# A change to a kernel

A Trainium2 kernel in Tile. Each change is traced through the code before it is run; then its result is given, and at the end why.

## The inputs

From the reference program:

~~~python
D_MODEL = 2048
BATCH = 1
SEQ = 128
DEPTH = 1
DEC_BATCH = 1
DEC_SEQ = 256
PAST_LEN = 128
GRID_W = 64
MLSTM_WIDTH = D_MODEL // 2
N_HEADS = 8
HEAD_DIM = MLSTM_WIDTH // N_HEADS
POOL_WIDTH = D_MODEL - MLSTM_WIDTH
POOL_WINDOWS = (2, 4, 8, 16)
N_POOL_GROUPS = len(POOL_WINDOWS)
POOL_GROUP_DIM = POOL_WIDTH // N_POOL_GROUPS
N_GATES = 4
PROJ_WIDTH = 4 * MLSTM_WIDTH + N_GATES * N_HEADS + POOL_WIDTH
D_FF = 4 * D_MODEL
CHUNK = 128
N_MOD = 6
EPS = 1e-6
kernel_name = "hymba_mlstm_pool_flow_step"
_drawn_inputs = setup_inputs
def setup_inputs(seed: int = 0) -> dict:
    key = jax.random.key(seed)
    ks = jax.random.split(key, 20)
    nrm = jax.random.normal
    f32 = jnp.float32
    x_prompt = nrm(ks[0], (BATCH, SEQ, D_MODEL), f32)
    x_sample = nrm(ks[1], (DEC_BATCH, DEC_SEQ, D_MODEL), f32)
    c = nrm(ks[2], (DEC_BATCH, D_MODEL), f32)
    state_C = 0.5 * nrm(ks[3], (DEC_BATCH, DEPTH, 2, N_HEADS, HEAD_DIM, HEAD_DIM), f32)
    state_n = 0.5 * nrm(ks[4], (DEC_BATCH, DEPTH, 2, N_HEADS, HEAD_DIM), f32)
    state_m = 0.5 * nrm(ks[5], (DEC_BATCH, DEPTH, 2, N_HEADS), f32)
    c_ctx = nrm(ks[6], (D_MODEL,), f32)
    w_in = nrm(ks[7], (DEPTH, D_MODEL, PROJ_WIDTH), f32) * D_MODEL ** -0.5
    ib = 0.1 * nrm(ks[8], (DEPTH, 2, N_HEADS), f32)
    fb = jnp.linspace(3.0, 6.0, N_HEADS, dtype=f32) + 0.1 * nrm(ks[9], (DEPTH, 2, N_HEADS), f32)
    gate_bias = jnp.stack([ib[:, 0], fb[:, 0], ib[:, 1], fb[:, 1]], axis=1)
    mlstm_norm_w = 1.0 + 0.1 * nrm(ks[10], (DEPTH, MLSTM_WIDTH), f32)
    pool_w = nrm(ks[11], (DEPTH, N_POOL_GROUPS, POOL_GROUP_DIM, POOL_GROUP_DIM), f32) * POOL_GROUP_DIM ** -0.5
    pool_scale = 1.0 + 0.1 * nrm(ks[12], (DEPTH, POOL_WIDTH), f32)
    w_out = nrm(ks[13], (DEPTH, MLSTM_WIDTH + POOL_WIDTH, D_MODEL), f32) * (MLSTM_WIDTH + POOL_WIDTH) ** -0.5
    ada_w = nrm(ks[14], (DEPTH, D_MODEL, N_MOD * D_MODEL), f32) * (0.5 * D_MODEL ** -0.5)
    ada_b = 0.02 * nrm(ks[15], (DEPTH, N_MOD * D_MODEL), f32)
    norm_w = 1.0 + 0.1 * nrm(ks[16], (DEPTH, 4, D_MODEL), f32)
    w1 = nrm(ks[17], (DEPTH, D_MODEL, D_FF), f32) * D_MODEL ** -0.5
    w2 = nrm(ks[18], (DEPTH, D_FF, D_MODEL), f32) * D_FF ** -0.5
    return {"x_prompt": x_prompt, "x_sample": x_sample, "c": c,
            "state_C": state_C, "state_n": state_n, "state_m": state_m,
            "c_ctx": c_ctx, "w_in": w_in, "gate_bias": gate_bias, "mlstm_norm_w": mlstm_norm_w,
            "pool_w": pool_w, "pool_scale": pool_scale, "w_out": w_out,
            "ada_w": ada_w, "ada_b": ada_b, "norm_w": norm_w, "w1": w1, "w2": w2}
def setup_inputs(seed=0):
    import zlib
    import numpy as np
    out = dict(_drawn_inputs(seed))
    spreads = {}
    factors = {'state_C': 5.431, 'state_n': 8.0, 'state_m': 8.0, 'mlstm_norm_w': 3.875}
    for name, (base, spread) in spreads.items():
        noise = np.random.default_rng([zlib.crc32(name.encode()), seed]).standard_normal(out[name].shape)
        drawn = base * np.exp(spread * noise) if base else spread * noise
        out[name] = __import__('jax').numpy.asarray(drawn.astype(out[name].dtype))
    for name, factor in factors.items():
        out[name] = (out[name] * factor).astype(out[name].dtype)
    return out
~~~

## The kernel

This version passes the check below. Parts that the changes do not touch are left out, as marked.

~~~python
from contextlib import ExitStack
import concourse.bass as bass
import concourse.tile as tile
from concourse import mybir
from concourse._compat import with_exitstack
F32 = mybir.dt.float32
F32R = mybir.dt.float32r
AF = mybir.ActivationFunctionType
ALU = mybir.AluOpType
AX = mybir.AxisListType
P = 128
D = 2048
KT = D // P
NTOK = 384
NH = 8
M = 1024
DFF = 8192
EPS = 1e-6
WINDOWS = (2, 4, 8, 16)
GROUPS = ((0, 128), (128, 384))
C_ID, C_ONE, C_SEL, C_U, C_NU, C_L, C_NL, C_PC, C_PL = 0, 1, 2, 3, 4, 5, 6, 7, 11
N_CST = 15
N_SLOT = 56
N_W = 4
N_ADA = 4
# ... lines 26 to 32 stand in the diff
def hymba_kernel(
    ctx: ExitStack,
    tc: tile.TileContext,
    x_prompt, x_sample, c, state_C, state_n, state_m, c_ctx, w_in, gate_bias, mlstm_norm_w,
    pool_w, pool_scale, w_out, ada_w, ada_b, norm_w, w1, w2, consts,
    y_prompt, y_sample, new_C, new_n, new_m,
):
    nc = tc.nc
    w_in, w_out, w1, w2, ada_w = w_in[0], w_out[0], w1[0], w2[0], ada_w[0]
# ... lines 42 to 54 stand in the diff
    cc = const.tile([P, 2, 16], F32, name="cc")
    vp_scope, pre_scope = ExitStack(), ExitStack()
# ... lines 57 to 62 stand in the diff
    vsb = [vp.tile([P, NH, 129], F32, name=f"v{i}") for i in range(3)]
    gsb = vp.tile([P, 3, 32], F32, name="gsb")
    x_tok = [pre.tile([P, D], F32, tag=f"x{i}", name=f"xtok{i}") for i in range(3)]
    for t, src in zip(x_tok, (x_prompt[0], x_sample[0, 0:128], x_sample[0, 128:256])):
        nc.sync.dma_start(t, src)
    nc.scalar.dma_start(prm[0:96, 1, :], ada_b[0].rearrange("(r p) -> r p", p=P))
    nc.scalar.dma_start(prm[0:64, 0, :], norm_w[0].rearrange("i (k p) -> (i k) p", p=P))
    nc.scalar.dma_start(prm[64:72, 0, :], mlstm_norm_w[0].rearrange("(k p) -> k p", p=P))
    nc.scalar.dma_start(prm[72:80, 0, :], pool_scale[0].rearrange("(k p) -> k p", p=P))
    gbias = const.tile([P, 32], F32, name="gbias")
    nc.gpsimd.dma_start(gbias, gate_bias[0].rearrange("g h -> (g h)").partition_broadcast(P))
    mprev = const.tile([40, 3], F32, name="mprev")
    nc.vector.memset(mprev, 0.0)
    for d in range(2):
        nc.gpsimd.dma_start(mprev[32 * d:32 * d + 8, 1 + d:2 + d], state_m[0, 0, d, :].unsqueeze(1))
    mhalf = const.tile([P, 8], F32, name="mhalf")
    nc.vector.memset(mhalf, -0.5)
    order = ExitStack()
    order.enter_context(tc.manual_schedule(engines={mybir.EngineType.PE, mybir.EngineType.DVE, mybir.EngineType.Activation}))
    cT = const.tile([P, 16, 38], F32, name="cT")
    nc.vector.memset(cT, 0.0)
    sg = const.tile([P, 2, 16], F32, name="sg")
# ... lines 85 to 94 left out
    def load_w(pieces, name, n=1024, after=(), later=None):
        raw = wp.tile([P, 1024], F32, tag="raw", name=f"raw_{name}", bufs=3)
        a = pieces[0][1].shape[1]
        rv = raw[:, 0:n].rearrange("p (a b) -> p a b", a=a)
        for off, src in pieces:
            load_w.ins = nc.sync.dma_start(rv[:, :, off:off + src.shape[2]], src).ins
        hi = wp.tile([P, 1024], F32R, tag="hi", name=f"hi_{name}", bufs=N_W)
        lo = wp.tile([P, 1024], F32R, tag="lo", name=f"lo_{name}", bufs=N_W)
# ... lines 103 to 113 left out
        nc.tensor.matmul(ps, lh, rh, start=start, stop=False)
        nc.tensor.matmul(ps, lh, rl, start=False, stop=False)
# ... lines 116 to 118 left out
    class Feed:
        def __init__(self, gen, rate):
            self.gen, self.rate, self.due = gen, rate, 0.0
        def __call__(self):
            self.due += self.rate
            while self.due >= 1.0:
                self.due -= 1.0
                next(self.gen, None)
        def finish(self):
            for _ in self.gen:
                pass
    def gemm_T(w, cols, xs, n, evac, feeds=(), korder=(0, 1, 2, 3), name="g", hold=None):
        wv = wview(w)
        acc = {}
        for g, c0 in enumerate(cols):
            for o in range(2):
                acc[g, o] = bank(f"acc_{name}_{c0}_{o}")
        for ki, kc in enumerate(korder):
            for g, c0 in enumerate(cols):
                hi, lo = load_w([(0, wv[:, 4 * kc:4 * kc + 4, c0:c0 + 256])], f"{name}_{c0}_{kc}", after=hold(ki, g) if hold else ())
                for k in range(4):
                    xh, xl = xs(4 * kc + k)
                    for o in range(2):
                        mm3(acc[g, o][:, 0:n], hi[:, k, o * P:(o + 1) * P], lo[:, k, o * P:(o + 1) * P],
                            xh[:, 0:n], xl[:, 0:n], ki == 0 and k == 0, ki == 3 and k == 3)
                for f in feeds:
                    f()
        for g, c0 in enumerate(cols):
            for o in range(2):
                evac(c0 // P + o, acc[g, o])
    def split_T(src, name, n=NTOK):
        hi, lo = slot(f"{name}h", F32R), slot(f"{name}l", F32R)
        nc.scalar.activation(hi[:, 0:n], src, AF.Copy)
        nc.vector.tensor_tensor(lo[:, 0:n], src, hi[:, 0:n].bitcast(F32), op=ALU.subtract)
        return hi, lo
    def rstd_cols(out, ss, n, scale):
        nc.vector.tensor_scalar(out, ss, scale, EPS, op0=ALU.mult, op1=ALU.add)
        nc.gpsimd.tensor_tensor(out, out, mhalf[:, 0:n], op=ALU.pow)
    def bcast_row(col, name, ps=None):
        dg = slot(f"dg_{name}")
        dgv = dg[:, 0:NTOK].rearrange("p (i t) -> p i t", t=P)
        nc.vector.tensor_tensor(dgv, ident.unsqueeze(1).to_broadcast([P, 3, P]), col.unsqueeze(2).to_broadcast([P, 3, P]), op=ALU.mult)
        ps = bank(f"bc_{name}") if ps is None else ps
        nc.tensor.matmul(ps[:, 0:NTOK], ones, dg[:, 0:NTOK], start=True, stop=True)
        return ps
    mod = const.tile([P, 6, KT, 2], F32, name="mod")
    aw = ada_w.rearrange("(p j) n -> p j n", j=16)
    def ada_mat(parts, tags=("ada",), raws=None):
        n, nk = len(parts), parts[0][2]
        w, nj = nk * P, 8 // nk
        ps = bank(f"ada_{parts[0][0]}_{parts[0][1]}")
        for b, (i, k0, _) in enumerate(parts):
            c0 = i * D + k0 * P
            for j0 in range(0, 16, nj):
                tag = tags[b % len(tags)]
# ... lines 174 to 180 stand in the diff
                    g = j % 4
                    nc.tensor.matmul(ps[32 * g:32 * g + 32, 0:w], cT[:, j, 6 - 2 * b:38 - 2 * b], raw[:, a, :],
# ... lines 183 to 189 stand in the diff
            nc.tensor.matmul(ps[:, 256 + 8 * k:256 + 8 * k + 2 * n], sb[:, k * P:(k + 1) * P], cst[:, C_SEL, 0:2 * n], start=True, stop=True)
        for b, (i, k0, _) in enumerate(parts):
            ada_finish(i, k0, nk, ps[:, 256:256 + 8 * nk].rearrange("p (k r) -> p k r", r=8)[:, :, 2 * b:2 * b + 2])
        yield
    def ada_finish(i, k0, nk, ps):
        v = mod[:, i, k0:k0 + nk, :]
        nc.vector.tensor_tensor(
            v, ps,
            abias[:, i, k0:k0 + nk].unsqueeze(2).to_broadcast([P, nk, 2]), op=ALU.add)
        if i in (1, 4):
            w = nw[:, i // 2, k0:k0 + nk].unsqueeze(2).to_broadcast([P, nk, 2])
            nc.vector.scalar_tensor_tensor(v, v, 1.0, w, op0=ALU.add, op1=ALU.mult)
        elif i in (2, 5):
            w = nw[:, 1 if i == 2 else 3, k0:k0 + nk].unsqueeze(2).to_broadcast([P, nk, 2])
            nc.vector.tensor_tensor(v, v, w, op=ALU.mult)
    def ada_vec(i, c, n, pool):
# ... lines 206 to 212 stand in the diff
        yield
        for t in range(16 // nj):
            ahead = load(t + 1) if t < 16 // nj - 1 else None
            for a in range(nj):
                for g in range(2):
                    cj = sg[:, g, nj * t + a:nj * t + a + 1]
                    if t == 0 and a == 0:
                        nc.vector.tensor_scalar(acc[:, g, :], raw[:, a, :], cj, None, op0=ALU.mult)
                    else:
                        nc.vector.scalar_tensor_tensor(acc[:, g, :], raw[:, a, :], cj, acc[:, g, :], op0=ALU.mult, op1=ALU.add)
            raw = ahead
            if ahead is not None:
                yield
        yield
        w = n // 2
        nk = w // P
        ps = bank(f"adav_{i}_{c}")
        for h in range(2):
# ... lines 231 to 237 stand in the diff
        for k in range(nk):
            nc.tensor.matmul(pf[:, 4 * k:4 + 4 * k], sb[:, k * P:(k + 1) * P], ident[:, 0:P:32], start=True, stop=True)
        for h in range(2):
            ada_finish(i, c // P + nk * h, nk, pf[:, 0:4 * nk].rearrange("p (k r) -> p k r", r=4)[:, :, 2 * h:2 * h + 2])
        yield
    ksteps = [(k, 2) for k in range(0, KT, 2)]
    NS = len(ksteps)
    def first_ada():
        for k0, nk in ksteps:
            yield from ada_mat([(0, k0, nk), (1, k0, nk)], ("ada", "lo") if k0 == 0 else ("ada",))
    ada0 = first_ada()
    pp = bank("pp")
# ... lines 250 to 252 left out
    nc.vector.tensor_copy(prmT[:, 0:80], pp[:, 96:176])
    ssq = const.tile([P, 3, 2], F32, name="ssq")
    junk = wp.tile([P, 1024], F32, tag="hi", name="junk", bufs=N_W)
    rx = const.tile([P, 3], F32, name="rx")
    for i in (0, 1, 2):
        for q in range(2):
# ... lines 259 to 265 stand in the diff
    def transpose_x(k):
        ps = bank(f"xt_{k}")
        for i in range(3):
            nc.tensor.transpose(ps[:, i * P:(i + 1) * P], x_tok[i][:, k * P:(k + 1) * P], ident)
        t = slot(f"xT{k}")
        if k % 2:
            nc.scalar.activation(t[:, 0:NTOK], ps[:, 0:NTOK], AF.Copy)
        else:
            nc.vector.tensor_copy(t[:, 0:NTOK], ps[:, 0:NTOK])
        xT.append(t)
    for op in X_ORDER:
        if op == "t":
            transpose_x(len(xT))
        elif op == "a":
            next(ada0)
        else:
            nc.vector.tensor_copy(rbc, bcast_row(rx, "rx")[:, 0:NTOK])
# ... lines 283 to 285 left out
    u_sb = [pre.tile([P, M], F32, tag=f"x{i}", name=f"u{i}") for i in range(3)]
# ... lines 287 to 289 left out
    def make_h(s, between=None):
        ts = []
        for k in range(ksteps[s][0], sum(ksteps[s])):
            t, hi, lo = slot(f"hm{k}"), slot(f"hh{k}", F32R), slot(f"hl{k}", F32R)
# ... lines 294 to 296 left out
        for n, (k, t, hi, lo) in enumerate(ts):
# ... lines 298 to 302 left out
            h.append((hi, lo))
        return i1.ins, i2.ins
    def load_chunk(s, ci, after=(), later=None):
        kind, c0, w = chunks[ci]
        ks = slice(ksteps[s][0], sum(ksteps[s]))
        if kind == "u":
            n, pieces = w, [(0, wv_in[:, ks, U0 + c0:U0 + c0 + w])]
        else:
            n, pieces = w * P, [(0, wv_in[:, ks, V0 + c0 * P:V0 + (c0 + w) * P])]
            if c0 == 6:
                pieces.append((n, wv_in[:, ks, 4 * M:4 * M + 32]))
                n += 32
        return load_w(pieces, f"{kind}_{c0}_{s}", ksteps[s][1] * n, after, later) + (n,)
# ... lines 316 to 319 left out
    order.close()
    for k in range(len(xT), KT):
        transpose_x(k)
    for s in range(NS):
        for ci, (kind, c0, w) in enumerate(chunks):
            k0, nk = ksteps[s]
# ... lines 326 to 332 stand in the diff
                for i in range(3):
                    sl = slice(i * P, (i + 1) * P)
                    nc.tensor.matmul(acc[i][:, 0:n], xh[:, sl], hi[:, k, :], start=k == 0, stop=False)
                    nc.tensor.matmul(acc[i][:, 0:n], xh[:, sl], lo[:, k, :], start=False, stop=False)
                    nc.tensor.matmul(acc[i][:, 0:n], xl[:, sl], hi[:, k, :], start=False, stop=k == nk - 1)
            for _ in range(ADA_STEPS[ci]):
# ... lines 339 to 341 left out
            for i in range(3):
                if kind == "u":
                    dst, src = u_sb[i][:, c0:c0 + w], acc[i][:, 0:n]
                else:
                    dst, src = vsb[i][:, c0:c0 + w, 0:128], acc[i][:, 0:w * P].rearrange("p (h e) -> p h e", e=P)
                if s == 0:
                    nc.scalar.activation(dst, src, AF.Copy)
                else:
                    nc.vector.tensor_tensor(dst, src, dst, op=ALU.add)
                if kind == "v" and c0 == 6:
                    nc.vector.tensor_tensor(gsb[:, i, :], acc[i][:, w * P:n], gbias if s == 0 else gsb[:, i, :], op=ALU.add)
    hx = lambda k: h[k]
    mix = [None] * KT
    def pooling():
        for gi in range(4):
            ph = []
            for ct in range(2):
# ... lines 359 to 365 stand in the diff
            for dt_ in range(2):
                ps = bank(f"poolo_{gi}_{dt_}")
                for ct in range(2):
                    s = slice(dt_ * P, (dt_ + 1) * P)
                    mm3(ps[:, 0:NTOK], hi[:, ct, s], lo[:, ct, s], ph[ct][0][:, 0:NTOK], ph[ct][1][:, 0:NTOK], ct == 0, ct == 1)
                ch = 2 * gi + dt_
                t = slot(f"mixp{ch}")
                nc.scalar.activation(t[:, 0:NTOK], ps[:, 0:NTOK], AF.Copy, scale=psc[:, ch:ch + 1])
                mix[8 + ch] = t
            yield
    tokc = ((0, 1, 2), (0, 2, 1))
    last = (127, 0)
    acol = vp.tile([P, 3, 2, 8], F32, name="acol")
    ecol = vp.tile([P, 3, 8, 2], F32, name="ecol")
    gcol = vp.tile([P, 3, 2, 8], F32, name="gcol")
    glast = vp.tile([P, 40], F32, name="glast")
    nT = vp.tile([P, 16], F32, name="nT")
    mrow = vp.tile([104, 3, P], F32R, name="mrow")
    pick = vp.tile([104, 40], F32R, name="pick")
    def gates():
        lf = vp.tile([P, 3, 2, 8], F32, name="lf")
        lt = vp.tile([P, 3, 2, 8], F32, name="lt")
# ... lines 388 to 396 left out
        for i in range(3):
            nc.vector.scalar_tensor_tensor(lf[:, i], fg[:, i], 0.0, lt[:, i], op0=ALU.min, op1=ALU.subtract)
# ... lines 399 to 401 left out
        nc.vector.scalar_tensor_tensor(pick, ident[0:104, 0:40], -1.0, ident[0:104, 64:104], op0=ALU.mult, op1=ALU.subtract)
        yield
        ps_a, ps_b = bank("ps_a"), bank("ps_b")
        tri = ((C_U, C_NU), (C_L, C_NL))
        for i in range(3):
            cols = slice(i * P, (i + 1) * P)
            for part in range(3):
                for d in range(2):
                    r = slice(32 * d, 32 * d + 8)
# ... lines 411 to 419 stand in the diff
            nc.scalar.activation(bS[r], ps_b[r, 0:NTOK].rearrange("p (i t) -> p i t", t=P), AF.Copy)
        mnew = vp.tile([40, 1], F32, name="mnew")
        for s in range(3):
            for d in range(2):
                r, i = slice(32 * d, 32 * d + 8), tokc[d][s]
                src = aS[r, i, :] if d == 0 else aS[r, i, ::-1]
                dst = mS[r, i, :] if d == 0 else mS[r, i, ::-1]
                nc.vector.tensor_tensor_scan(dst, src, src, mprev[r, i:i + 1], op0=ALU.max, op1=ALU.max)
                if s < 2:
                    out = mnew[r] if s == 0 else mprev[r, tokc[d][2]:tokc[d][2] + 1]
                    nc.vector.tensor_tensor(out, bS[r, i, last[d]:last[d] + 1], mS[r, i, last[d]:last[d] + 1], op=ALU.add)
                    if s == 0:
                        nc.gpsimd.dma_start(new_m[0, 0, d, :].unsqueeze(1), mnew[r])
        nc.scalar.activation(mrow, mS, AF.Copy)
        for d in range(2):
            r = slice(32 * d, 32 * d + 8)
            nc.vector.tensor_tensor(mrow[64 + 32 * d:72 + 32 * d], mS[r], mrow[r].bitcast(F32), op=ALU.subtract)
        for i in (1, 2):
            nc.scalar.activation(gS[0:40, i, :], mS[0:40, i, :], AF.Exp, scale=-1.0, bias=mprev[:, i:i + 1])
        nc.vector.tensor_tensor(bS[0:40], bS[0:40], mS[0:40], op=ALU.add)
        nc.scalar.activation(bS[0:40], bS[0:40], AF.Exp, scale=-1.0)
        gd = vp.tile([40, 40], F32, name="gd")
        for d, cols in ((0, slice(0, 32)), (1, slice(32, 40))):
            nc.vector.tensor_scalar(gd[:, cols], ident[0:40, cols], gS[0:40, 1 + d, last[d]:last[d] + 1], None, op0=ALU.mult)
        yield
        for src, dst in ((aS, acol), (bS, ecol), (gS, gcol)):
# ... lines 446 to 453 left out
        ps = bank("ps_n0")
# ... lines 455 to 472 left out
    def attention(hp):
# ... lines 474 to 481 left out
        ws4 = att.tile([P, 4, 2], F32, tag="ws", name=f"ws_{hp}")
# ... lines 483 to 508 left out
        def weighted(i, d, sp):
            ws = ws4[:, steps.index((i, d))]
# ... lines 511 to 526 left out
        def outputs(i):
            hs = att.tile([P, 2, P], F32, tag="hs", name=f"hs_{hp}_{i}", bufs=3)
# ... lines 529 to 612 left out
    att = att_scope.enter_context(tc.tile_pool(name="att", bufs=2))
# ... lines 614 to 634 left out
    ps = bank("ps_nout")
# ... lines 636 to 644 left out
    def accumulate_sq(src, acc, first, name):
        if first:
            nc.scalar.activation(acc[:, 0:NTOK], src, AF.Square)
        else:
            t = slot(f"sq_{name}")
            nc.scalar.activation(t[:, 0:NTOK], src, AF.Square)
            nc.gpsimd.tensor_tensor(acc[:, 0:NTOK], acc[:, 0:NTOK], t[:, 0:NTOK], op=ALU.add)
    def evac_mo(t, ps):
        if t < KT - 2:
            accumulate_sq(ps[:, 0:NTOK], sqa, t == 0, f"mo{t}")
        else:
            sqs.append(slot(f"sq_mo{t}"))
            with tc.high_priority():
                nc.scalar.activation(sqs[-1][:, 0:NTOK], ps[:, 0:NTOK], AF.Square)
        mo[t] = ps
        for u in ((t,) if t < KT - 2 else () if t == KT - 2 else (KT - 2, KT - 1)):
            m = slot(f"mo{u}")
            nc.scalar.activation(m[:, 0:NTOK], mo[u][:, 0:NTOK], AF.Copy)
            mo[u] = m
    for cols in ([0, 256], [512], [768], [1024], [1280], [1536], [1792]):
        gemm_T(w_out, cols, lambda k: mixs[k], NTOK, evac_mo, (ada1, ada2), korder=(2, 3, 0, 1), name="wo")
    ada1.finish()
# ... lines 667 to 672 stand in the diff
        for n, acc in enumerate(accs):
            for i in range(3):
                token_rstd_rows.ins = nc.tensor.matmul(
                    ps[:, 496 + 3 * n + i:497 + 3 * n + i], acc[:, i * P:(i + 1) * P], ones[:, 0:1], start=True, stop=True).ins
        r = const.tile([P, 3], F32, name=f"r_{name}")
        if na == 1:
            rstd_cols(r, ps[:, 496:499], 3, 1.0 / D)
        else:
            nc.vector.tensor_reduce(r, ps[:, 496:496 + 3 * na].rearrange("p (n i) -> p i n", i=3), axis=AX.X, op=ALU.add)
            rstd_cols(r, r, 3, 1.0 / D)
        if between is not None:
            between()
        return bcast_row(r, name, ps)
    mlp = ctx.enter_context(tc.tile_pool(name="mlp", bufs=2))
# ... lines 687 to 693 stand in the diff
                sh = mod[:, 3, k, g:g + 1]
                nc.scalar.activation(hi[:, a:b], t[:, a:b], AF.Identity, bias=sh)
# ... lines 696 to 712 stand in the diff
        yield
    xr = []
# ... lines 715 to 720 stand in the diff
            for _ in range(4):
                next(gfg)
    with tc.manual_schedule(engines={mybir.EngineType.PE}):
        r1bc = token_rstd_rows([sqa, sqs[0], sqs[1]], "r1", fill)
        fill()
    sqb = slot("sqb")
# ... lines 727 to 729 left out
    def make_h2(k):
        if k < KT - N_X:
            hi, lo = slot(f"h2h{k}", F32R), slot(f"h2l{k}", F32R)
        else:
            hi, lo = (mlp.tile([P, 386], F32R, name=f"h2{c}{k}", bufs=1) for c in "hl")
        m = mo[k]
        for g, (a, b) in enumerate(GROUPS):
            nc.vector.scalar_tensor_tensor(m[:, a:b], m[:, a:b], mod[:, 2, k, g:g + 1], r1bc[:, a:b], op0=ALU.mult, op1=ALU.mult)
        nc.vector.tensor_tensor(m[:, 0:NTOK], xr[k][:, 0:NTOK], m[:, 0:NTOK], op=ALU.add)
        for g, (a, b) in enumerate(GROUPS):
            sc = mod[:, 4, k, g:g + 1]
            i1 = nc.scalar.activation(hi[:, a:b], m[:, a:b], AF.Copy, scale=sc)
            i2 = nc.vector.scalar_tensor_tensor(lo[:, a:b], m[:, a:b], sc, hi[:, a:b].bitcast(F32), op0=ALU.mult, op1=ALU.subtract)
        make_h2.ins = i1.ins, i2.ins
        nc.scalar.activation(hi[:, 384:386], mod[:, 3, k, :], AF.Copy)
        nc.vector.tensor_tensor(lo[:, 384:386], mod[:, 3, k, :], hi[:, 384:386].bitcast(F32), op=ALU.subtract)
        h2.append((hi, lo))
    def hx2(k):
# ... lines 748 to 750 left out
    def square_x1(k, eng):
        if k == 0:
            nc.scalar.activation(sqb[:, 0:NTOK], mo[k][:, 0:NTOK], AF.Square)
            return
        t = slot(f"sq_x1{k}")
        nc.scalar.activation(t[:, 0:NTOK], mo[k][:, 0:NTOK], AF.Square)
# ... lines 757 to 763 stand in the diff
                nc.gpsimd.dma_start(x1_blk[:, :, c0:c0 + 32], t[32 * b:32 * b + 32, :].rearrange("p (s c) -> p s c", c=32))
            mo[k] = None
            yield
# ... lines 767 to 773 stand in the diff
        for g, (a, b) in enumerate(GROUPS):
            nc.scalar.activation(z[:, a:b], z[:, a:b], AF.Relu, bias=bz[:, g:g + 1])
        nc.vector.tensor_tensor(z, z, z, op=ALU.mult)
        hid[t] = split_T(z, f"hid{t}")
    w2v = wview(w2)
    def mlp_mm(acc, k, t, xh, xl, hi, lo, ch):
        s = slice(t * P, (t + 1) * P)
        nc.tensor.matmul(acc, xh[:, s], hi, start=k == 8 * ch, stop=False)
        nc.tensor.matmul(acc, xh[:, s], lo, start=False, stop=False)
        nc.tensor.matmul(acc, xl[:, s], hi, start=False, stop=k == 8 * ch + 7)
    def mlp_out(ch, feeds=(), done=None):
        for n in range(4):
            ws = []
            acc = [bank(f"y_{ch}_{n}_{i}") for i in range(3)] if done is None or n < 3 else None
            for k0 in range(8 * ch, 8 * ch + 8, 2):
                w = load_w([(0, w2v[:, k0:k0 + 2, n * 512:(n + 1) * 512])], f"w2_{k0}_{n}")
                ws.append(w)
                if done is None or n < 3:
                    for k in range(2):
                        for i in range(3):
                            mlp_mm(acc[i], k0 + k, i, *hid[k0 + k], w[0][:, k, :], w[1][:, k, :], ch)
                for f in feeds:
                    f()
            if done is not None and n == 3:
                return ws
            for i in range(3):
                dst = y[i][:, n * 512:(n + 1) * 512]
                if ch == 0:
                    nc.vector.tensor_copy(dst, acc[i])
                else:
                    nc.vector.tensor_tensor(dst, acc[i], dst, op=ALU.add)
                if done is not None:
                    done(i, n * 512, n * 512 + 512)
    grp = lambda n: n * 256
    late = []
    def first_side():
        for n in range(3):
            if n == 0:
                with tc.issue_after(mm3.ins):
                    next(gfg)
            yield
            for k in range(4 * n, 4 * n + 4):
                square_x1(k, nc.gpsimd)
            yield
            yield
        for k in range(12, 16):
            square_x1(k, nc.vector)
        yield
        late.append(nc.vector.tensor_copy(r2bc, token_rstd_rows([sqb], "r2")[:, 0:NTOK]).ins)
        yield
        yield
        yield from store_x1()
    def gate_late():
        while True:
            with tc.issue_after(late[0]):
# ... lines 829 to 844 stand in the diff
                gf[g, hf] = t
        for i in range(3):
            for a, b in pieces:
                x1t[i, a] = slot(f"x1t{i}_{a}")
                nc.gpsimd.dma_start(x1t[i, a][:, 0:b - a], x1_dram[i].rearrange("q t c -> (q t) c")[:, a:b])
# ... lines 850 to 856 stand in the diff
        nc.vector.tensor_tensor(y[i][:, a:b], y[i][:, a:b], gf[min(i, 1), a // 1024][:, a % 1024:a % 1024 + b - a], op=ALU.mult)
    def norm_y(i, n):
        r = ry[:, i:i + 1]
        nc.vector.tensor_reduce(r, ssy[:, i, 0:n], axis=AX.X, op=ALU.add)
        rstd_cols(r, r, 1, 1.0 / D)
    def residual(i):
        dst = y_prompt[0] if i == 0 else y_sample[0, (i - 1) * P:i * P]
        for n, (a, b) in enumerate(pieces):
            nc.vector.scalar_tensor_tensor(y[i][:, a:b], y[i][:, a:b], ry[:, i:i + 1], x1t[i, a][:, 0:b - a], op0=ALU.mult, op1=ALU.add)
            (nc.sync if n % 2 else nc.scalar).dma_start(dst[:, a:b], y[i][:, a:b])
            yield
    def last_part(ws):
        side = iter(())
        for i, a, b in ((0, 0, 512), (1, 0, 512), (2, 0, 256), (2, 256, 512)):
            acc = bank(f"y_7_3_{i}_{a}")
            for k in range(8):
                w = ws[k // 2]
                mlp_mm(acc[:, 0:b - a], 56 + k, i, *hid[56 + k], w[0][:, k % 2, a:b], w[1][:, k % 2, a:b], 7)
            dst = y[i][:, 1536 + a:1536 + b]
            nc.vector.tensor_tensor(dst, acc[:, 0:b - a], dst, op=ALU.add)
            done(i, 1536 + a, 1536 + b, side if a else iter(()))
# ... lines 878 to 880 left out
            else:
                norm_y(i, 5 if i == 2 else 4)
                for _ in side:
                    pass
                side = residual(i)
                if i == 0:
                    for _ in side:
# ... lines 888 to 908 stand in the diff
    import numpy as np
    f = np.float32
    i = np.arange(P)
    le = (i[:, None] <= i[None, :]).astype(f)
    ge = (i[:, None] >= i[None, :]).astype(f)
    s = np.zeros((P, P), f)
# ... lines 915 to 918 left out
    for row in (128, 64):
        for w in WINDOWS:
            m = np.zeros((P, P), f)
            for t in range(P):
                r0 = t // row * row
                lo, hi = max(t - w // 2, r0), min(t + w // 2, r0 + row)
                m[lo:hi, t] = 1.0 / (hi - lo)
                m[t, t] -= 1.0
            mats.append(m)
    return np.concatenate(mats, axis=1)
_INS = ['x_prompt', 'x_sample', 'c', 'state_C', 'state_n', 'state_m', 'c_ctx', 'w_in', 'gate_bias', 'mlstm_norm_w',
        'pool_w', 'pool_scale', 'w_out', 'ada_w', 'ada_b', 'norm_w', 'w1', 'w2', 'consts']
_OUTS = [((1, 128, 2048), 'float32'), ((1, 256, 2048), 'float32'), ((1, 1, 2, 8, 128, 128), 'float32'),
         ((1, 1, 2, 8, 128), 'float32'), ((1, 1, 2, 8), 'float32')]
def kernel(**inputs):
# ... lines 934 to 941 left out
    for name in _INS:
        a = _np.ascontiguousarray(inputs[name])
        arrays[f"in_{name}_dram"] = a
        args.append(nc.dram_tensor(f"in_{name}_dram", a.shape, _mybir.dt.from_np(a.dtype), kind="ExternalInput").ap())
    for i, (shape, dtype) in enumerate(_OUTS):
        dt = _mybir.dt.from_np(_np.dtype(dtype))
        args.append(nc.dram_tensor(f"out_{i}_dram", shape, dt, kind="ExternalOutput").ap())
# ... lines 949 to 952 left out
~~~

## The check

Each version is built for the chip and then run in the instruction-level simulator with its race detector on. The run must end, and the outputs must be finite and agree with the reference within bounds. A version can fail by a data race, a semaphore race, a deadlock, NaN or inf, wrong values, a read of memory that it has not written, or a refusal by the build. The simulator fills memory that was never written with NaN and refuses most reads of bytes that still belong to an earlier tile. Tile gives a tile its slot at its first write; tiles of one tag take their slots in the order in which the code first writes them, while other ready work may be reordered; a deadlock over slots is found when the kernel is built.

## Change 1, to the kernel above

~~~diff
--- before.py
+++ after.py
@@ -26,7 +26,9 @@
 N_E = 1
 ADA_STEPS = (4, 0, 5, 0, 0)
 X_ORDER = "tatatatabtatatatat"
-N_X = 2
+N_X = 4
+RATE_GF = 0.65
+S_FIRST, S_LAST = 2, 6
 RATES = (1.5, 1.3, 1.3)
 RATE_MAT = 0.35
 @with_exitstack
@@ -42,13 +44,15 @@
     const = ctx.enter_context(tc.tile_pool(name="const", bufs=1))
     wp = ctx.enter_context(tc.tile_pool(name="wp", bufs=3))
     slots = ctx.enter_context(tc.tile_pool(name="slots", bufs=N_SLOT))
+    ada_scope = ExitStack()
+    adap = [ada_scope.enter_context(tc.tile_pool(name="adap", bufs=1))]
     psum = ctx.enter_context(tc.tile_pool(name="psum", bufs=8, space=bass.MemoryType.PSUM))
     dram = ctx.enter_context(tc.tile_pool(name="dram", bufs=1, space=bass.MemoryType.DRAM))
     def slot(name, dt=F32):
         return slots.tile([P, 386], dt, tag="t", name=name)
     def bank(name):
         return psum.tile([P, 512], F32, tag="ps", name=name)
-    cst = const.tile([P, N_CST, P], F32, name="cst")
+    cst = const.tile([P, 3, P], F32, name="cst")
     cs_src = consts.rearrange("p (n q) -> p n q", q=P)
     ident = cst[:, C_ID, :]
     ones = cst[:, C_ONE, :]
@@ -57,6 +61,7 @@
     vp = vp_scope.enter_context(tc.tile_pool(name="vp", bufs=1))
     pre = pre_scope.enter_context(tc.tile_pool(name="pre", bufs=1))
     prm = pre.tile([P, 2, P], F32, name="prm")
+    masks = vp.tile([P, N_CST - 3, P], F32, name="masks")
     nc.sync.dma_start(cc[:, 0, :], c_ctx.rearrange("(p j) -> p j", j=16))
     nc.scalar.dma_start(cc[:, 1, :], c[0].rearrange("(p j) -> p j", j=16))
     nc.sync.dma_start(cst[:, 0:3], cs_src[:, 0:3])
@@ -174,7 +179,7 @@
                 if raws and tag is None:
                     raw = raws.pop(0).rearrange("p (j c) -> p j c", c=w)
                 else:
-                    raw = wp.tile([P, nj, w], F32, tag=tag, name=f"ada_raw_{i}_{k0}_{j0}", bufs=N_W if tag == "lo" else N_ADA)
+                    raw = (wp if tag == "lo" else adap[0]).tile([P, nj, w], F32, tag=tag, name=f"ada_raw_{i}_{k0}_{j0}", bufs=N_W if tag == "lo" else N_ADA)
                 nc.sync.dma_start(raw, aw[:, j0:j0 + nj, c0:c0 + w])
                 for a in range(nj):
                     j = j0 + a
@@ -183,7 +188,7 @@
                                      start=b == 0 and j < 4, stop=b == n - 1 and j >= 12)
                 if b < n - 1 or j0 + nj < 16:
                     yield
-        sb = wp.tile([P, 512], F32, tag="adasb", name=f"ada_sb_{parts[0][0]}_{parts[0][1]}", bufs=1)
+        sb = adap[0].tile([P, 512], F32, tag="adasb", name=f"ada_sb_{parts[0][0]}_{parts[0][1]}", bufs=1)
         nc.scalar.activation(sb[:, 0:w], ps[:, 0:w], AF.Copy)
         yield
         for k in range(nk):
@@ -206,7 +211,7 @@
         acc = pool.tile([P, 2, n], F32, tag="adaacc", name=f"ada_acc_{i}_{c}", bufs=1)
         c0, nj = i * D + c, 1024 // n
         def load(t):
-            raw = wp.tile([P, nj, n], F32, tag="ada", name=f"ada_raw_{i}_{c}_{t}", bufs=N_ADA)
+            raw = adap[0].tile([P, nj, n], F32, tag="ada", name=f"ada_raw_{i}_{c}_{t}", bufs=N_ADA)
             nc.sync.dma_start(raw, aw[:, nj * t:nj * t + nj, c0:c0 + n])
             return raw
         raw = load(0)
@@ -231,7 +236,7 @@
             for g in range(2):
                 r = 32 * (2 * h + g)
                 nc.tensor.matmul(ps[r:r + 32, 0:w], ones[:, 0:32], acc[:, g, h * w:(h + 1) * w], start=True, stop=True)
-        sb = wp.tile([P, 512], F32, tag="adasb", name=f"adav_sb_{i}_{c}", bufs=1)
+        sb = adap[0].tile([P, 512], F32, tag="adasb", name=f"adav_sb_{i}_{c}", bufs=1)
         nc.scalar.activation(sb[:, 0:w], ps[:, 0:w], AF.Copy)
         yield
         pf = bank(f"adaf_{i}_{c}")
@@ -259,7 +264,7 @@
             nc.scalar.activation(junk, x_tok[i][:, q * 1024:(q + 1) * 1024], AF.Square, accum_out=ssq[:, i, q:q + 1])
     xT_dram = dram.tile([P, KT, NTOK], F32, name="xT_dram")
     xT = []
-    rbc = const.tile([P, NTOK], F32, name="rbc")
+    rbc = pre.tile([P, NTOK], F32, name="rbc")
     ss = const.tile([P, 3], F32, name="ss")
     nc.vector.tensor_reduce(ss, ssq, axis=AX.X, op=ALU.add)
     rstd_cols(rx, ss, 3, 1.0 / D)
@@ -326,7 +331,7 @@
             hi, lo, n = w_first if s == 0 and ci == 0 else load_chunk(s, ci, h_ins if s == 0 else ())
             if s == NS - 1 and ci == 4:
                 with tc.issue_after(load_w.ins):
-                    nc.sync.dma_start(cst[:, 3:N_CST], cs_src[:, 3:N_CST])
+                    nc.sync.dma_start(masks, cs_src[:, 3:N_CST])
             acc = [bank(f"{kind}_{c0}_{s}_{i}") for i in range(3)]
             for k in range(nk):
                 xh, xl = h[k0 + k]
@@ -359,7 +364,7 @@
                 ps = bank(f"pool_{gi}_{ct}")
                 for i in range(3):
                     c0 = gi * 256 + ct * P
-                    nc.tensor.matmul(ps[:, i * P:(i + 1) * P], u_sb[i][:, c0:c0 + P], cst[:, (C_PC if i == 0 else C_PL) + gi, :], start=True, stop=True)
+                    nc.tensor.matmul(ps[:, i * P:(i + 1) * P], u_sb[i][:, c0:c0 + P], masks[:, (C_PC if i == 0 else C_PL) + gi - 3, :], start=True, stop=True)
                 ph.append(split_T(ps[:, 0:NTOK], f"p{gi}{ct}"))
             hi, lo = load_w([(0, pool_w[0, gi].rearrange("(k p) n -> p k n", p=P))], f"pw{gi}", n=512)
             yield
@@ -411,9 +416,9 @@
                     if part == 0:
                         nc.tensor.matmul(ps_a[r, cols], gv[:, i, d, 0, :], ident, start=True, stop=False)
                     elif part == 1:
-                        nc.tensor.matmul(ps_a[r, cols], lf[:, i, d, :], cst[:, tri[d][1], :], start=False, stop=True)
+                        nc.tensor.matmul(ps_a[r, cols], lf[:, i, d, :], masks[:, tri[d][1] - 3, :], start=False, stop=True)
                     else:
-                        nc.tensor.matmul(ps_b[r, cols], lf[:, i, d, :], cst[:, tri[d][0], :], start=True, stop=True)
+                        nc.tensor.matmul(ps_b[r, cols], lf[:, i, d, :], masks[:, tri[d][0] - 3, :], start=True, stop=True)
         for d in range(2):
             r = slice(32 * d, 32 * d + 8)
             nc.vector.tensor_copy(aS[r], ps_a[r, 0:NTOK].rearrange("p (i t) -> p i t", t=P))
@@ -667,6 +672,7 @@
     ada2.finish()
     att_scope.close()
     vp_scope.close()
+    ada_scope.close()
     def token_rstd_rows(accs, name, between=None):
         ps = bank(f"tr_{name}")
         na = len(accs)
@@ -687,7 +693,7 @@
     gf_dram = dram.tile([32, P], F32, name="gf_dram")
     def norm_h2():
         for k, (hi, lo) in enumerate(h2):
-            t = mlp.tile([P, NTOK], F32, tag="z", name=f"h2n{k}")
+            t = mlp.tile([P, NTOK], F32, tag="z", name=f"h2n{k}", bufs=5)
             nc.vector.tensor_tensor(t, hi[:, 0:NTOK].bitcast(F32), lo[:, 0:NTOK].bitcast(F32), op=ALU.add)
             nc.vector.tensor_tensor(t, t, r2bc, op=ALU.mult)
             for g, (a, b) in enumerate(GROUPS):
@@ -696,17 +702,34 @@
                 nc.vector.scalar_tensor_tensor(lo[:, a:b], t[:, a:b], sh, hi[:, a:b].bitcast(F32), op0=ALU.add, op1=ALU.subtract)
             yield
     def evac_normed(t, ps):
-        z = mlp.tile([P, NTOK], F32, tag="z", name=f"z{t}")
+        z = mlp.tile([P, NTOK], F32, tag="z", name=f"z{t}", bufs=5)
         nc.scalar.activation(z, ps[:, 0:NTOK], AF.Relu)
         nc.vector.tensor_tensor(z, z, z, op=ALU.mult)
         hid[t] = split_T(z, f"hid{t}")
+    z_even = []
+    def evac_pair(t, ps):
+        z = mlp.tile([P, NTOK], F32, tag="z", name=f"z{t}", bufs=5)
+        nc.scalar.activation(z, ps[:, 0:NTOK], AF.Relu)
+        nc.scalar.activation(z, z, AF.Square)
+        if t % 2 == 0:
+            z_even.append(z)
+            return
+        z0, s = z_even.pop(), mlp.tile([P, NTOK], F32, tag="z", name=f"s{t}", bufs=5)
+        a11, a21, a12, a22 = z0[:, P:2 * P], z0[:, 2 * P:], z[:, P:2 * P], z[:, 2 * P:]
+        s1, s2, s4 = (s[:, i * P:(i + 1) * P] for i in range(3))
+        tt = nc.vector.tensor_tensor
+        tt(s1, a21, a22, op=ALU.add)
+        tt(a21, a11, a21, op=ALU.subtract)
+        tt(s2, s1, a11, op=ALU.subtract)
+        tt(s4, a12, s2, op=ALU.subtract)
+        hid[t - 1], hid[t], hid["s", t] = split_T(z0, f"hid{t - 1}"), split_T(z, f"hid{t}"), split_T(s, f"hs{t}")
     y = [mlp.tile([P, D], F32, name=f"y{i}", bufs=1) for i in range(3)]
     def gate_f():
         yield from ada_mat([(5, 0, 2), (5, 2, 2)], ("ada", None), [y[i][:, 1024 * n:1024 * n + 1024] for i in range(2) for n in range(2)])
         for q in (1, 2, 3):
-            yield from ada_vec(5, 512 * q, 512, mlp)
+            yield from ada_vec(5, 512 * q, 512, adap[0])
         ps = bank("gfT")
-        t = mlp.tile([32, P], F32, name="gfT", bufs=1)
+        t = adap[0].tile([32, P], F32, name="gfT", bufs=1)
         nc.tensor.transpose(ps[0:32, 0:P], mod[:, 5].rearrange("p k g -> p (k g)"), ident)
         nc.vector.tensor_copy(t, ps[0:32, 0:P])
         nc.gpsimd.dma_start(gf_dram, t)
@@ -715,6 +738,8 @@
     for k in range(KT):
         xr.append(slot(f"xTr{k}"))
         nc.gpsimd.dma_start(xr[k][:, 0:NTOK], xT_dram[:, k, :])
+    gate_scope = ExitStack()
+    adap[0] = gate_scope.enter_context(tc.tile_pool(name="adap2", bufs=1))
     gfg = gate_f()
     def fill():
         with tc.issue_after(token_rstd_rows.ins):
@@ -757,7 +782,7 @@
         eng.tensor_tensor(sqb[:, 0:NTOK], sqb[:, 0:NTOK], t[:, 0:NTOK], op=ALU.add)
     def store_x1():
         for k in range(KT):
-            t = mlp.tile([P, NTOK], F32, tag="x1b", name=f"x1b{k}")
+            t = adap[0].tile([P, NTOK], F32, tag="x1b", name=f"x1b{k}", bufs=2)
             nc.vector.transpose(t, mo[k][:, 0:NTOK])
             for b in range(4):
                 c0 = k * P + 32 * b
@@ -767,7 +792,7 @@
     hid = {}
     r2bc = const.tile([P, NTOK], F32, name="r2bc")
     def evac_hid(t, ps):
-        z = mlp.tile([P, NTOK], F32, tag="z", name=f"z{t}")
+        z = mlp.tile([P, NTOK], F32, tag="z", name=f"z{t}", bufs=5)
         bz = mlp.tile([P, 2], F32, tag="bz", name=f"bz{t}")
         nc.vector.tensor_copy(bz, ps[:, 384:386])
         nc.vector.tensor_tensor(z, ps[:, 0:NTOK], r2bc, op=ALU.mult)
@@ -829,16 +854,19 @@
                 if next(gfg, "end") == "end":
                     return
             yield
-    fx, ff, fn = Feed(first_side(), 1.0), Feed(gate_late(), 0.2), Feed(norm_h2(), 1.0)
+    fx, ff, fn = Feed(first_side(), 1.0), Feed(gate_late(), RATE_GF), Feed(norm_h2(), 1.0)
     gemm_T(w1, [grp(0), grp(1), grp(2)], hx2, 386, evac_hid, (fx,), name="w1", hold=lambda ki, g: make_h2.ins if ki == 1 and g == 0 else ())
     gemm_T(w1, [grp(3)], hx2, 386, evac_hid, (fx,), name="w1")
+    tails = []
     pieces = [(a, min(a + NTOK, D)) for a in range(0, D, NTOK)]
     gf = {}
     x1t = {}
     def load_tail():
+        tail = ctx.enter_context(tc.tile_pool(name="tail", bufs=1))
+        tails.append(tail)
         for g in range(2):
             for hf in range(2):
-                t = wp.tile([P, 1024], F32, tag="ada", name=f"gf{g}{hf}", bufs=N_ADA)
+                t = tail.tile([P, 1024], F32, name=f"gf{g}{hf}")
                 nc.gpsimd.dma_start(
                     t.rearrange("p (k c) -> p k c", c=P),
                     gf_dram.rearrange("(k g) c -> g k c", g=2)[g, 8 * hf:8 * hf + 8].partition_broadcast(P))
@@ -850,7 +878,7 @@
     ssy = mlp.tile([P, 3, 5], F32, name="ssy", bufs=1)
     ry = mlp.tile([P, 3], F32, name="ry", bufs=1)
     def done(i, a, b, side=iter(())):
-        jk = mlp.tile([P, 512], F32, tag="jk", name=f"jky{i}_{a}", bufs=1)
+        jk = tails[0].tile([P, 512], F32, tag="jk", name=f"jky{i}_{a}", bufs=1)
         n = a // 512 + (a % 512 > 0)
         nc.scalar.activation(jk[:, 0:b - a], y[i][:, a:b], AF.Square, accum_out=ssy[:, i, n:n + 1])
         next(side, None)
@@ -888,21 +916,115 @@
                         pass
         for _ in side:
             pass
+    def mlp_seven(ch, n, strp, r16, r7):
+        k0, c0, first = 8 * ch, 512 * n, ch == S_FIRST
+        raws = {}
+        for m, (r, c) in enumerate(((0, 0), (1, 0), (1, 1), (0, 1))):
+            pool, tag = ((wp, "raw"), (strp, "raw2"))[m % 2]
+            raws[r, c] = pool.tile([P, 1024], F32, tag=tag, name=f"w2_{ch}_{n}_{r}{c}", bufs=3)
+            nc.sync.dma_start(raws[r, c].rearrange("p (j q) -> p j q", q=256),
+                              w2v[:, k0 + r:k0 + 8:2, c0 + 256 * c:c0 + 256 * c + 256])
+        b11, b21, b22, b12 = raws.values()
+        banks = {m: bank(f"y_{ch}_{n}_{m}") for m in ("x7", "yz", "16", "23", "45")}
+        def split(raw, name):
+            hi = wp.tile([P, 1024], F32R, tag="hi", name=f"hi_{ch}_{n}_{name}", bufs=N_W)
+            lo = wp.tile([P, 1024], F32R, tag="lo", name=f"lo_{ch}_{n}_{name}", bufs=N_W)
+            nc.scalar.activation(hi, raw, AF.Copy)
+            nc.vector.tensor_tensor(lo, raw, hi.bitcast(F32), op=ALU.subtract)
+            return hi, lo
+        def product(m, half, row, tok, w, start=True, stop=True):
+            acc = banks[m][:, 256 * half:256 * half + 256]
+            for j in range(4):
+                t = k0 + 2 * j
+                xh, xl = hid["s", t + 1] if row == 2 else hid[t + row]
+                xh, xl = xh[:, tok * P:(tok + 1) * P], xl[:, tok * P:(tok + 1) * P]
+                wh, wl = (v[:, 256 * j:256 * j + 256] for v in w)
+                nc.tensor.matmul(acc, xh, wh, start=start and j == 0, stop=False)
+                nc.tensor.matmul(acc, xh, wl, start=False, stop=False)
+                nc.tensor.matmul(acc, xl, wh, start=False, stop=stop and j == 3)
+        def add(dst, m, half=None):
+            src = banks[m] if half is None else banks[m][:, 256 * half:256 * half + 256]
+            nc.vector.tensor_tensor(dst, src, dst, op=ALU.add)
+        ys = [y[i][:, c0:c0 + 512] for i in range(3)]
+        tt = nc.vector.tensor_tensor
+        if first:
+            tt(ys[1][:, 256:], ys[1][:, 256:], ys[2][:, 256:], op=ALU.subtract)
+        w = split(b11, "b11")
+        product("x7", 0, 0, 0, w)
+        product("16", 0, 0, 1, w)
+        tt(b11, b12, b11, op=ALU.subtract)
+        w = split(b21, "b21")
+        product("yz", 0, 1, 0, w)
+        product("23", 0, 1, 1, w)
+        yx = ys[0].rearrange("p (a q) -> p a q", a=2)
+        tt(yx, banks["x7"][:, 0:256].unsqueeze(1).to_broadcast([P, 2, 256]), yx, op=ALU.add)
+        w = split(b22, "b22")
+        product("yz", 1, 1, 0, w, stop=False)
+        product("23", 1, 2, 2, w)
+        tt(b12, b22, b12, op=ALU.subtract)
+        w = split(b11, "t1")
+        product("yz", 1, 0, 0, w, start=False)
+        product("45", 1, 2, 0, w)
+        tt(b22, b22, b11, op=ALU.subtract)
+        w = split(b12, "t3")
+        product("x7", 1, 0, 2, w)
+        add(ys[1], "23")
+        tt(b21, b21, b22, op=ALU.subtract)
+        w = split(b22, "t2")
+        product("16", 1, 2, 1, w)
+        add(ys[0], "yz")
+        w = split(b21, "t4")
+        product("45", 0, 1, 2, w)
+        if first:
+            nc.scalar.activation(r7[:, n], banks["x7"][:, 256:], AF.Copy)
+            nc.scalar.activation(r16[:, n], banks["16"], AF.Copy)
+        else:
+            add(r7[:, n], "x7", 1)
+            add(r16[:, n], "16")
+        add(ys[2], "45")
+    def seven_done(n, r16, r7):
+        tt = nc.vector.tensor_tensor
+        ys = [y[i][:, 512 * n:512 * n + 512] for i in range(3)]
+        r1, r6, v = r16[:, n, 0:256], r16[:, n, 256:], r7[:, n]
+        tt(ys[1][:, 0:256], ys[1][:, 0:256], r1, op=ALU.add)
+        tt(r6, r6, r1, op=ALU.add)
+        tt(v, v, r6, op=ALU.add)
+        tt(r6, r6, ys[2][:, 256:], op=ALU.add)
+        tt(ys[1][:, 256:], ys[1][:, 256:], r6, op=ALU.add)
+        y2 = ys[2].rearrange("p (a q) -> p a q", a=2)
+        tt(y2, y2, v.unsqueeze(1).to_broadcast([P, 2, 256]), op=ALU.add)
+    def w1_group(g, feeds=(), n=NTOK):
+        ch = g // 4
+        evac = evac_hid if n == 386 else evac_pair if S_FIRST <= ch <= S_LAST else evac_normed
+        gemm_T(w1, [grp(g)], hx2, n, evac, feeds, name="w1")
     for ch in range(8):
-        if ch == 0:
-            gemm_T(w1, [grp(4)], hx2, 386, evac_hid, (ff, fx), name="w1")
-        elif ch < 7:
-            gemm_T(w1, [grp(4 * ch + 4)], hx2, NTOK, evac_normed, (ff, fx), name="w1")
-        if ch == 6:
-            ff.finish()
-        if ch == 7:
+        if ch < S_FIRST:
+            w1_group(4 * ch + 4, (ff, fx), 386 if ch == 0 else NTOK)
+            mlp_out(ch, (ff, fx, fn) if ch == 0 else (ff, fx))
+            if ch == 0:
+                fn.finish()
+            for g in range(1, 4):
+                w1_group(4 * ch + 4 + g, (ff,))
+        elif ch <= S_LAST:
+            if ch == S_FIRST:
+                ff.finish()
+                gate_scope.close()
+                str_scope = ExitStack()
+                strp = str_scope.enter_context(tc.tile_pool(name="strp", bufs=1))
+                r16, r7 = strp.tile([P, 4, 512], F32, name="r16"), strp.tile([P, 4, 256], F32, name="r7")
+            for n in range(4):
+                mlp_seven(ch, n, strp, r16, r7)
+                if n == 1:
+                    w1_group(4 * ch + 4)
+            if ch == S_LAST:
+                for n in range(4):
+                    seven_done(n, r16, r7)
+                str_scope.close()
+            for g in range(1, 4):
+                w1_group(4 * ch + 4 + g)
+        else:
             load_tail()
-        ws = mlp_out(ch, (ff, fx, fn) if ch == 0 else (ff, fx), done if ch == 7 else None)
-        if ch == 0:
-            fn.finish()
-        if ch < 7:
-            for g in range(1, 4):
-                gemm_T(w1, [grp(4 * ch + 4 + g)], hx2, NTOK, evac_normed, (ff,), name="w1")
+            ws = mlp_out(ch, (), done)
     with tc.manual_schedule(engines={mybir.EngineType.DVE}):
         last_part(ws)
 def _consts():
~~~

### Trace

1. The hunks in order.
 - Constants: `N_X` 2→4, with `RATE_GF`, `S_FIRST`, `S_LAST` new.
 - `adap` pool and `ada_scope`; `cst` shrinks from 15 to 3 blocks; `masks` (12 blocks) enters `vp`.
 - `ada_mat`, `ada_vec`: tags "ada", "adasb" move from `wp` to `adap[0]`.
 - `rbc` moves to `pre`; the late mask DMA writes `masks`, and the pooling and gate matmuls read `masks`.
 - `ada_scope.close()` follows `vp_scope.close()`.
 - Tag "z" gets bufs=5; `evac_pair` is new; `gate_f` draws on `adap[0]`, which becomes `adap2` under `gate_scope`.
 - `x1b` moves to `adap[0]`; the `ff` rate becomes 0.65; `gf` and `jk` move to a `tail` pool.
 - `mlp_seven`, `seven_done`, `w1_group` and a new chunk loop: five PSUM banks per call, tags "raw", "raw2", "hi", "lo", and `r16`, `r7`.

2. Mask indices. `masks` holds blocks 3..14. Pooling uses C_PC-3 = 4..7 and C_PL-3 = 8..11; gates use 0..3. All lie below 12, and `nc.sync.dma_start(masks, cs_src[:, 3:N_CST])` writes all twelve during s = NS-1, ci = 4, before pooling and gates. C_SEL = 2 stays in `cst`. The attention lines are left out; they are marked as untouched, so no printed line reads `cst` past block 2.

3. Lifetimes of the scoped pools. Could a generator still use `adap` after `ada_scope.close()`? `ada1.finish()` and `ada2.finish()` precede it. `gfg` is lazy: its first `next` comes in `fill`, after `adap[0]` was replaced by `adap2`. `store_x1` reads `adap[0]` when it runs. `first_side` has 9+1+2 yields, then 16 from `store_x1`: 28. `fx` is called 12+4 times before the loop, 4+16 times in chunk 0, so it is exhausted in chunk 0. `gate_scope.close()` comes at chunk 2, after `ff.finish()`. Close order is att, vp, ada; later adap2, strp, tail, each opened after the previous is closed.

4. Does `gate_late` find `late[0]` at the faster rate? It is appended on call 11 of `fx`; sixteen calls precede the first `ff` call. Yes. Does a faster gate touch `y` after chunk 0 has written it? `ada_mat` borrows `y` for four loads of part b=1; that generator has 7 yields before its copy to `sb`, and two `fill` calls make 8 steps. The borrow ends before the loop.

5. `evac_pair` algebra. With k even in `z0` and k odd in `z`, and token tiles 1 and 2: `s1` = A21+A22, then `a21` becomes A11-A21 (S3), `s2` = S1-A11, `s4` = A12-S2. Each old value is read before its overwrite: `a21` enters `s1` first. Token tile 0 is unmodified in both. Row 2 of `product` holds S1, S2, S4 at tok 0, 1, 2; row 0 tok 2 is S3. `hid["s", t]` has odd t, and `hid["s", t + 1]` with even t matches.

6. `mlp_seven` weights. The dict order gives b11, b21, b22, b12 for (r, c) = (0,0), (1,0), (1,1), (0,1). Then b11 ← B12-B11 = T1, b12 ← B22-B12 = T3 (b22 still original), b22 ← B22-T1 = T2, b21 ← B21-T2 = -T4. Each in-place write comes after the split of the old content, and Tile orders the write after that read. The slice `k0 + r:k0 + 8:2` has four blocks, j ↔ k0+2j+r, which agrees with `hid[t + row]`.

7. Products. Token 0 left: A0e·B11 + A0o·B21. Right: A0e·B11 (broadcast) + A0o·B22 + A0e·T1 = A0e·B12 + A0o·B22. "16" = P1, P6; "23" = P2, P3; "45" = -P4, P5; x7 half 1 = P7. `seven_done`: y1 left gets P1+P2. r6 becomes U2 = P1+P6 and v becomes U3 = U2+P7. r6 then takes y2 right, which is the earlier y2 plus ΣP5; the `first` subtraction of the old y2 from y1 cancels that part. y2 gets U3 on both halves, after r6 has read it. All four blocks are right.

8. PSUM bits. The Trainium skill's PSUM page states that `first_mm` clears the bits of the whole bank, so a second group may destroy an open one. In "x7", "16" and "23" half 0 is finished before half 1 starts; in "45" half 1 finishes before half 0. In "yz", half 0 finishes at b21; half 1 starts at b22 with `stop=False`, and its T1 part continues with `start=False`. No start falls between these two, so the bits remain set and it adds. Finished data is not cleared.

9. Operands. Each `add` has one PSUM and one SBUF input, and the broadcast add also has one. Engine accesses to a bank that PE is still to write (x7 half 0 read, half 1 written later) are ordered by Tile's same-bank tracking. PSUM slots: five banks here and two for `gemm_T`, out of 8.

10. Slots, 56. h2 takes 12×2 = 24. A paired chunk takes 4×6 = 24. `w1_group(4 * ch + 4)` after n = 1 adds 6: 54. The other three groups follow the chunk's last reads. At chunk 1: 24+16+6 = 46. At chunk 0 h2 is smaller than before by four slots, while `mo` drains as it did. Tag "z": a pair needs 3 of 5. Tags "raw" and "raw2": two per call out of 3 each. "hi" and "lo": four, and each split is used at once by products in the same order. No cycle appears.

11. Space at the gate phase, in bytes. wp 12288+32768 = 45056; slots 56×1568 = 87808 (1544 padded to 32); mlp 24576+7680+8×1568+160 = 44960; adap2 16384+2048+4096+512+3072 = 26112; printed const tiles with about 700 for the parameter transpose come to about 7600. Together about 211500 against about 208 KiB from the Trainium skill's SBUF page. The old layout adds to about 210400, so growth is roughly 1.1 KiB. Left-out constant tiles decide the remaining margin of about 1.3 KiB. Early on, the moved tiles only change pool.

12. Precision. The split products and the fp32 sums keep nearly full fp32; the seven-product form enlarges rounding by a small factor only. `RATE_GF` does not change the values.

13. Weighing: no certain fault was found. The riskiest new access is the "yz" half 1 continuation, with `start=False` and no start between. What remains is the narrow space margin and left-out readers of `cst`. The version is expected to pass.

Verdict before the run: it passes the check (chance of passing: 80 in 100).

### Result

The version passed the check.

## Why change 1 passed

A near version deadlocked:

~~~text
DeadlockException: Deadlock detected!
Tile s17_8668 (needed by I-8669, InstTensorTensor from kernel.py::721) is waiting for a slot of tag 'z' of pool 'mlp' (bufs=2); all of that tag's slots are held by z16_8662, z17_8665.
Tile w2_2_1_01_9789 (needed by I-9790, InstDMACopy from kernel.py::925) is waiting for a slot of tag 'raw2' of pool 'strp' (bufs=3); all of that tag's slots are held by w2_2_0_01_9605, w2_2_0_10_9601, w2_2_1_10_9785.
Tile hi_2_0_t3_9729 (needed by I-9731, InstActivation from kernel.py::932) is waiting for a slot of tag 'hi' of pool 'wp' (bufs=4); all of that tag's slots are held by hi_2_0_b11_9613, hi_2_0_b21_9642, hi_2_0_b22_9671, hi_2_0_t1_9700.
[cut]
~~~

From that version to this one:

~~~diff
--- before.py
+++ after.py
@@ -694,5 +694,5 @@
     def norm_h2():
         for k, (hi, lo) in enumerate(h2):
-            t = mlp.tile([P, NTOK], F32, tag="z", name=f"h2n{k}")
+            t = mlp.tile([P, NTOK], F32, tag="z", name=f"h2n{k}", bufs=5)
             nc.vector.tensor_tensor(t, hi[:, 0:NTOK].bitcast(F32), lo[:, 0:NTOK].bitcast(F32), op=ALU.add)
             nc.vector.tensor_tensor(t, t, r2bc, op=ALU.mult)
@@ -703,5 +703,5 @@
             yield
     def evac_normed(t, ps):
-        z = mlp.tile([P, NTOK], F32, tag="z", name=f"z{t}")
+        z = mlp.tile([P, NTOK], F32, tag="z", name=f"z{t}", bufs=5)
         nc.scalar.activation(z, ps[:, 0:NTOK], AF.Relu)
         nc.vector.tensor_tensor(z, z, z, op=ALU.mult)
@@ -709,5 +709,5 @@
     z_even = []
     def evac_pair(t, ps):
-        z = mlp.tile([P, NTOK], F32, tag="z", name=f"z{t}")
+        z = mlp.tile([P, NTOK], F32, tag="z", name=f"z{t}", bufs=5)
         nc.scalar.activation(z, ps[:, 0:NTOK], AF.Relu)
         nc.scalar.activation(z, z, AF.Square)
@@ -715,5 +715,5 @@
             z_even.append(z)
             return
-        z0, s = z_even.pop(), mlp.tile([P, NTOK], F32, tag="z", name=f"s{t}")
+        z0, s = z_even.pop(), mlp.tile([P, NTOK], F32, tag="z", name=f"s{t}", bufs=5)
         a11, a21, a12, a22 = z0[:, P:2 * P], z0[:, 2 * P:], z[:, P:2 * P], z[:, 2 * P:]
         s1, s2, s4 = (s[:, i * P:(i + 1) * P] for i in range(3))
@@ -793,5 +793,5 @@
     r2bc = const.tile([P, NTOK], F32, name="r2bc")
     def evac_hid(t, ps):
-        z = mlp.tile([P, NTOK], F32, tag="z", name=f"z{t}")
+        z = mlp.tile([P, NTOK], F32, tag="z", name=f"z{t}", bufs=5)
         bz = mlp.tile([P, 2], F32, tag="bz", name=f"bz{t}")
         nc.vector.tensor_copy(bz, ps[:, 384:386])
~~~

The place most likely to break is tag "z". `evac_pair` keeps two evacuated tiles alive, the one popped from `z_even` and the current `z`, and then needs a third for its sums: `mlp.tile([P, NTOK], F32, tag="z", name=f"s{t}", bufs=5)`. Its first writer, `tt(s1, a21, a22, op=ALU.add)`, reads both earlier tiles, so neither can be released before the third has a slot. The other evacuations shown need only one "z" tile at a time. Three live tiles fit in five slots.

The near version left this tag at the pool's `bufs=2`. Its message names the cycle: s17_8668 waits in 'z' while z16_8662 and z17_8665 hold both slots. The needing instruction, I-8669, is an InstTensorTensor from line 721; counted on from the hunk at 715, that line is the first `tt`.

The 'raw2' and 'hi' lines in the message likely follow from that. The products read `hid` tiles that `evac_pair` splits only after that first `tt`, so the weight tiles stayed held.

The deciding rule, that a tile keeps its slot until all its accessors are done, comes from the language's release rule and is confirmed by the message. The build found this cycle, so nothing reached a chip.

The trace in hindsight. Step 10 decided it with "a pair needs 3 of 5": two held tiles plus the sum tile, against five slots. The recount of its 54 slots holds: 24 for h2, 24 for a paired chunk, 6 for the next pair.

One sentence of step 6 is too broad: it says that each in-place write comes after the split of the old content, but the old content of `b12` is never split. Only the T1 and T3 subtractions read it, and T1 comes before the overwrite, so the result is unaffected. 

The totals in step 11 recount to about 211536 bytes, against 210384 before. They rest partly on left-out constant tiles; the pass settles that doubt for the build. The pass also settles step 13's doubt about left-out readers of `cst`. Step 12's "small factor only" was a guess, which the value check bears out for these inputs. Whether the numbers hold on a chip was not run.

To carry over. When a change makes a function hold tiles of one tag across calls and then asks for another of that tag, count those alive at the first write of the last one, and compare that with the tag's `bufs`.
